# A change to a kernel

A Trainium2 kernel in raw Bass. Each change is traced through the code before it is run; then its result is given, and at the end why.

## The inputs

From the reference program:

~~~python
D_MODEL = 1024
BATCH = 1
SEQ = 512
DEPTH = 2
N_MIXERS = 2
N_POOL_GROUPS = 4
POOL_GROUP = D_MODEL // N_POOL_GROUPS
POOL_WINDOWS = (2, 4, 8, 16)
N_HEADS = 16
QK_NOPE = 64
QK_ROPE = 32
V_HEAD = 64
Q_LORA = D_MODEL // 4
KV_LORA = D_MODEL // 8
ROPE_THETA = 10000.0
D_FF = 11 * D_MODEL // 4
Q_BLOCK = 128
EPS = 1e-6
N_MOD = 9
N_POOL_LAYERS = (DEPTH + 1) // 2
N_MLA_LAYERS = DEPTH // 2
ATTN_SCALE = (QK_NOPE + QK_ROPE) ** -0.5
HEAD_DIM = 64
SB_HEADS = 8
SB_WIDTH = SB_HEADS * HEAD_DIM
NSA_HEADS = 8
NSA_KV_HEADS = 2
NSA_GROUP = NSA_HEADS // NSA_KV_HEADS
NSA_WIDTH = NSA_HEADS * HEAD_DIM
NSA_KV_WIDTH = NSA_KV_HEADS * HEAD_DIM
NSA_BRANCHES = 3
CMP_LEN = 32
CMP_STRIDE = 16
CMP_HIDDEN = 256
SEL_BLOCK = 64
SEL_TOP_N = 8
WINDOW = 512
NORM_EPS = 1e-6
FORCED_BONUS = 1e4
NEG_INF = -1e30
N_IN = 4 * SB_WIDTH + NSA_WIDTH + 6 * NSA_KV_WIDTH + NSA_BRANCHES * NSA_HEADS + NSA_WIDTH + 2 * D_MODEL
_drawn_inputs = setup_inputs
def setup_inputs(seed=0):
    out = dict(first_inputs(seed))
    for name, value in second_inputs(seed + 1).items():
        if name != "x":
            out[name + "_2"] = value
    return out
def setup_inputs(seed=0):
    import zlib
    import numpy as np
    out = dict(_drawn_inputs(seed))
    spreads = {}
    factors = {'pool_b': 3.956,
     'mla_q_norm': 6.183,
     'norm_g_2': 8.0,
     'q_norm_g_2': 8.0,
     'k_norm_g_2': 8.0,
     'cmp_pe_2': 8.0,
     'cmp_b1_2': 8.0}
    for name, (base, spread) in spreads.items():
        noise = np.random.default_rng([zlib.crc32(name.encode()), seed]).standard_normal(out[name].shape)
        drawn = base * np.exp(spread * noise) if base else spread * noise
        out[name] = __import__('jax').numpy.asarray(drawn.astype(out[name].dtype))
    for name, factor in factors.items():
        out[name] = (out[name] * factor).astype(out[name].dtype)
    return out
~~~

## The kernel

This version passes the check below. Parts that the changes do not touch are left out, as marked.

~~~python
from contextlib import ExitStack
import numpy as np
import concourse.bass as bass
from concourse import mybir
ALU = mybir.AluOpType
ACT = mybir.ActivationFunctionType
AXX = mybir.AxisListType.X
F32 = mybir.dt.float32
F32R = mybir.dt.float32r
I32 = mybir.dt.int32
P = 128
D = 1024
S = 512
NC = D // P
# ... lines 15 to 17 left out
RAW, RING, LEAD = 2, 4, 2
# ... lines 19 to 30 left out
        self.sem, self.values, self.planned, self.given = sem, {}, 0, 0
    def plan(self, *labels):
        for label in labels:
            assert label not in self.values, label
            self.planned += 1
            self.values[label] = self.planned
# ... lines 37 to 39 left out
    def at(self, label):
        return self.values[label]
    def give(self, instruction, label):
        self.given += 1
        assert self.values[label] == self.given, (label, self.values[label], self.given)
        instruction.then_inc(self.sem, 1)
# ... lines 46 to 50 left out
        self.tile, self.sem, self.count, self.free = tile, sem, 0, None
    def plan(self):
        self.count += 16
        return self.count
class Chain:
    def __init__(self, engine, sem):
        self.engine, self.sem, self.n = engine, sem, 0
# ... lines 58 to 62 left out
    def step(self, instruction):
        self.link(instruction)
        self.sync()
class Columns:
    def __init__(self):
        self.at, self.n = {}, 0
    def add(self, name, n):
        self.at[name] = self.n
# ... lines 71 to 81 left out
def kernel_program(nc, stream, ada, xT, params, consts, constsr, pool_band, mla_rope, rope_cst,
                   pos, w2, held, out, NU):
    col = param_columns()
    with ExitStack() as ctx:
        top = [(nc.sbuf_base + 63) // 64 * 64]
        def at(name, shape, dt=F32):
            size = 4 * int(np.prod(shape[1:]))
            made = nc.alloc_sbuf_tensor_at(name, shape, dt, offset=top[0])
            top[0] += (size + 31) // 32 * 32
            return made
# ... lines 92 to 103 left out
        rstd = at("rstd", [P, S])
        ta_base = top[0]
        ta = at("ta", [P, 2, S])
        tb = at("tb", [P, 2, S])
        par = at("par", [P, col.n])
        mod_base = top[0]
        mod = at("mod", [P, 18, NC])
        acol = at("acol", [P, NC])
# ... lines 112 to 116 left out
        stat = at("stat", [P, 6, 4])
# ... lines 118 to 120 left out
        h_hi = at("h_hi", [P, NC, S], F32R)
        h_lo = at("h_lo", [P, NC, S], F32R)
# ... lines 123 to 178 left out
        psum = ctx.enter_context(nc.psum_tensor("psum", [P, 8, S], F32))
# ... lines 180 to 190 left out
        hi_ready, lo_ready, lo_begun = sem("hi_ready"), sem("lo_ready"), sem("lo_begun")
# ... lines 192 to 200 left out
        sums = Signal(sem("sums"))
# ... lines 202 to 204 left out
        roots = Signal(sem("roots"))
# ... lines 206 to 209 left out
        x_ready = Signal(sem("x_ready"))
        scaled = Signal(sem("scaled"))
        part_hi = Signal(sem("part_hi"))
        h_ready = Signal(sem("h_ready"))
# ... lines 214 to 224 left out
        own = {}
        def bank(g):
            return psum[:, g % 4]
# ... lines 228 to 231 left out
        def plan_loads(first, end):
            for u in range(first, end):
# ... lines 234 to 236 left out
                slot.free = (lo_ready, u + 1)
                cur.r += 1
                cur.d += 1
        def plan_pair_load(L, j, name, slot, d, u, free):
# ... lines 241 to 243 left out
            if u is not None:
# ... lines 245 to 252 left out
        FULL = ("ffn0", ("hy", 1))
        FFNS = ("ffn0", "ffn1", "ffn2", "ffn3")
        def plan_pre(L):
            if L in FULL:
                for c in range(NC):
                    sq_ready.plan((L, "pre", c))
                    sums.plan((L, "pre", c))
                for signal in (roots, inverses, spread):
                    signal.plan((L, "pre"))
            for c in range(NC):
                scaled.plan((L, c))
                part_hi.plan((L, c))
                h_ready.plan((L, c))
        def plan_post(L):
            F = (L, "post")
            sq_ready.plan_loop(F, 2 * NC)
# ... lines 269 to 275 stand in the diff
                    signal.plan((F, which))
            for c in range(NC):
                x_ready.plan((L, c))
        def plan_ffn(L):
            u, g = own[L, "u"], own[L, "g"] = cur.u, cur.g
# ... lines 281 to 296 left out
            for j in range(PAIRS):
# ... lines 298 to 309 left out
                plan_pair_load(L, j, "a21", z, d + 2, None, (lo_ready, u + 5))
                plan_pair_load(L, j, "a22", b, d + 3, None, (lo_ready, u + 6))
                plan_pair_load(L, j, "last", w, d + 3, u + 6, (lo_ready, u + 7))
# ... lines 313 to 330 left out
        def plan_pool(L):
            own[L, "u"], own[L, "g"] = cur.u, cur.g
            plan_pre(L)
            part_hi.plan((L, "band"))
            h_ready.plan((L, "band"))
            scaled.plan((L, "columns"))
# ... lines 337 to 351 left out
        def split_hi(act, u):
            if u >= own["units"]:
                return
            tile, ready, count = source[u]
            act.wait_ge(ready, count)
            if u >= RING:
# ... lines 358 to 368 stand in the diff
                op = dve.scalar_tensor_tensor(out=w_lo[:, u % RING], in0=source[u][0], scalar=-1.0, in1=low,
                                              op0=ALU.mult, op1=ALU.subtract)
            else:
                op = dve.tensor_tensor(w_lo[:, u % RING], source[u][0], low, ALU.subtract)
            op.then_inc(lo_ready, 1)
        def low_gpsimd(pool, u):
            pool.wait_ge(hi_ready, u + 1)
            pool.tensor_tensor(w_lo[:, u % RING], source[u][0], w_hi[:, u % RING].bitcast(F32),
                               ALU.subtract).then_inc(lo_ready, 1)
        def lows_gpsimd(pool, first, end):
            pool.wait_ge(lo_ready, first)
            for u in range(first, end):
                low_gpsimd(pool, u)
        def fetch(sp, u):
            slot, free, d = home[u]
            if free is not None:
                sp.wait_ge(*free)
            sp.dma_start(slot.tile, stream[d]).then_inc(slot.sem, 16)
        def three_passes(pe, dst, weights, moving, first=True, last=True, skip=False):
# ... lines 388 to 394 left out
        def unit_blocks(u, blocks, width=P):
            s = u % RING
            return [(w_hi[:, s, b * width:(b + 1) * width], w_lo[:, s, b * width:(b + 1) * width])
                    for b in blocks]
        def chunks_of(hi, lo, ks):
            return [(hi[:, k], lo[:, k]) for k in ks]
# ... lines 401 to 407 stand in the diff
                    c = k if m < 3 else k - lag
                    if not 0 <= c < NC:
                        continue
                    if c == 0:
                        pe.wait_ge(lo_ready, u + m + 1)
                        free_bank(pe, g + m)
                    mm = three_passes(pe, bank(g + m), unit_blocks(u + m, [c]), chunks_of(h_hi, h_lo, [c]),
# ... lines 415 to 417 left out
        def dense(pe, u, g):
            pe.wait_ge(lo_ready, u + 1)
            free_bank(pe, g)
            mm = three_passes(pe, bank(g), unit_blocks(u, range(NC)), chunks_of(h_hi, h_lo, range(NC)))
# ... lines 422 to 430 left out
        def column_sums(pe, squares, b, place, first=False):
            for t in range(4):
                at_ = (4 * place + t) * WIDE
                mm = pe.matmul(psum[:, b, at_:at_ + WIDE], squares[:, t * P:(t + 1) * P], ones[:, 0:WIDE],
                               start=(first and t == 0), stop=True, skip_group_check=True)
            return mm
        def sum_columns(b, place):
            return psum[:, b, 4 * place * WIDE:4 * (place + 1) * WIDE:WIDE]
        def keep_busy(pe, b, count):
            for _ in range(count):
                pe.matmul(psum[:, b, 0:P], ident[:], ones[:], start=True, stop=True, skip_group_check=True)
        def spread_pe(pe, label, row, b):
            pe.wait_ge(inverses.sem, inverses.at(label))
            for t in range(4):
                mm = pe.matmul(psum[:, b, t * P:(t + 1) * P], stat[:, row, t:t + 1].broadcast_to((P, P)),
                               ident[:], start=(t == 0), stop=(t == 3), skip_group_check=True)
            spread.give(mm, label)
        def full_act(act, L, sources):
            for c, (src, wait) in enumerate(sources):
                if wait:
                    act.wait_ge(*wait)
                if c >= 2:
                    act.wait_ge(sums.sem, sums.at((L, "pre", c - 2)))
                sq_ready.give(act.activation(sq[:, c % 2], src, ACT.Square, scale=1.0 / 32), (L, "pre", c))
            act.wait_ge(sums.sem, sums.at((L, "pre", NC - 1)))
            roots.give(act.activation(stat[:, 3], sum_columns(4, 0), ACT.Sqrt, bias=eps[:, 0:1]), (L, "pre"))
        def full_pe(pe, L):
            for c in range(NC):
                pe.wait_ge(sq_ready.sem, sq_ready.at((L, "pre", c)))
                sums.give(column_sums(pe, sq[:, c % 2], 4, 0, first=(c == 0)), (L, "pre", c))
        def full_dve(dve, L):
            dve.wait_ge(roots.sem, roots.at((L, "pre")))
            inverses.give(dve.reciprocal(stat[:, 5], stat[:, 3]), (L, "pre"))
            if L == "ffn0":
                means_of_x(dve)
        def means_of_x(dve):
            dve.tensor_copy(stat[:, 0], sum_columns(4, 0))
        def pre_act(act, L, shift=None, between=None):
            for c in range(NC):
                act.wait_ge(scaled.sem, scaled.at((L, c)))
                if shift is None:
                    op = act.activation(h_hi[:, c], tb[:, c % 2], ACT.Copy)
                else:
                    op = act.activation(h_hi[:, c], tb[:, c % 2], ACT.Identity, bias=mod[:, shift, c:c + 1])
# ... lines 475 to 480 left out
        def scale_dve(dve, L, c, columns):
            if c >= 2:
                dve.wait_ge(h_ready.sem, h_ready.at((L, c - 2)))
# ... lines 484 to 487 left out
        def low_dve(dve, L, c, shift):
            dve.wait_ge(part_hi.sem, part_hi.at((L, c)))
            if shift is None:
                op = dve.tensor_tensor(h_lo[:, c], tb[:, c % 2], h_hi[:, c].bitcast(F32), ALU.subtract)
            else:
                op = dve.scalar_tensor_tensor(out=h_lo[:, c], in0=tb[:, c % 2], scalar=mod[:, shift, c:c + 1],
                                              in1=h_hi[:, c].bitcast(F32), op0=ALU.add, op1=ALU.subtract)
            h_ready.give(op, (L, c))
        def column_dve(dve, own_order, to, gains, index, weight=1.0):
            dve.wait_ge(mod_ready, index + 1)
            own_order.step(dve.scalar_tensor_tensor(out=to[:], in0=mod[:, index], scalar=1.0, in1=gains,
                                                    op0=ALU.add, op1=ALU.mult))
            if weight != 1.0:
                own_order.step(dve.tensor_scalar(to[:], to[:], weight, None, ALU.mult))
        def pre_dve(dve, L, columns, shift=None):
            dve.wait_ge(spread.sem, spread.at((L, "pre")))
            scale_dve(dve, L, 0, columns)
            for c in range(NC):
                if c + 1 < NC:
                    scale_dve(dve, L, c + 1, columns)
                low_dve(dve, L, c, shift)
        def post_chunk_act(act, L, n, g, y, scale=1.0 / 32, bias=0.0):
# ... lines 510 to 519 left out
            to_y, to_z = ((std[:], tb[:, 0]) if n == 0 else (ta[:, 0], ta[:, 1]) if n == NC - 1
# ... lines 521 to 525 left out
        def post_chunk_dve(dve, own_order, L, n, g, y):
# ... lines 527 to 529 left out
            if L == "pool":
                b = col.at["pool_b"] + n
                op = dve.tensor_scalar(y(n), bank(g + n), par[:, b:b + 1], pool_col[:, 0, n:n + 1],
# ... lines 533 to 539 left out
            product = dve.scalar_tensor_tensor(out=rstd[:] if n == 0 else tb[:, 1], in0=X[:, n], scalar=2.0 / D,
# ... lines 541 to 543 left out
            else:
                own_order.step(product)
                added = dve.tensor_tensor(rstd[:], rstd[:], tb[:, 1], ALU.add)
                if L != "pool" and n < NC - 1:
                    own_order.link(added)
                    dve.wait_ge(sq_ready.sem, sq_ready.at(F) + 2 * n + 2)
                    own_order.link(dve.tensor_tensor(std[:], std[:], sq[:, 0], ALU.add))
                    added = dve.tensor_tensor(tb[:, 0], tb[:, 0], sq[:, 1], ALU.add)
# ... lines 552 to 554 left out
        def post_pe(pe, L):
            F = (L, "post")
            squares, chunks = sq_ready.at(F), gathered.at(F)
            last_y, last_z = ta[:, 0], ta[:, 1]
            pe.wait_ge(gathered.sem, chunks + NC - 1)
# ... lines 560 to 581 stand in the diff
                tile = (sq, sq_odd)[n % 2]
                if n > 1:
                    pool.wait_ge(squares_added.sem, squares_added.at((F, n - 1)))
                pool.wait_ge(sq_ready.sem, sq_ready.at(F) + 2 * n + 1)
                pool.tensor_tensor(std[:], std[:], tile[:, 0], ALU.add)
                pool.wait_ge(sq_ready.sem, sq_ready.at(F) + 2 * n + 2)
                squares_added.give(pool.tensor_tensor(tb[:, 0], tb[:, 0], tile[:, 1], ALU.add), (F, n))
        def post_act(act, L, ahead):
# ... lines 590 to 610 stand in the diff
            dve.wait_ge(roots.sem, roots.at((F, "s")))
            inverses.give(dve.reciprocal(stat[:, 5], stat[:, 3]), (F, "s"))
            dve.wait_ge(spread.sem, spread.at((F, "r")))
            moved = {}
            def move(c):
                own_order.link(dve.tensor_tensor(ta[:, c % 2], y(c), psum[:, 6], ALU.mult))
# ... lines 617 to 625 stand in the diff
                if c == 0:
                    dve.wait_ge(spread.sem, spread.at((F, "s")))
                else:
# ... lines 629 to 636 stand in the diff
                return psum[:, 7, n * WIDE:n * WIDE + w]
            pe.wait_ge(value.sem, value.at("silu_c"))
            pe.wait_ge(first_loaded[0], 16)
            for k in range(BY_PE):
# ... lines 641 to 649 left out
        def first_rows_dve(dve):
# ... lines 651 to 660 left out
            def shift(k):
# ... lines 662 to 670 left out
            for k in range(NC):
                if k >= BY_PE:
                    shift(k)
# ... lines 674 to 677 left out
        def shift_dve(dve):
            b = col.at["ada_b"]
            dve.wait_ge(ada_sum, 1)
            dve.tensor_tensor(mod[:, 0], psum[:, 7, 0:NC * WIDE:WIDE], par[:, b:b + NC], ALU.add).then_inc(mod_ready, 1)
# ... lines 682 to 700 left out
        def ada_close_dve(dve, j):
            b = col.at["ada_b"]
            dve.wait_ge(ada_sum, j + 1)
            dve.tensor_tensor(mod[:, j], psum[:, 6, 0:NC], par[:, b + NC * j:b + NC * (j + 1)],
                              ALU.add).then_inc(mod_ready, 1)
        def gains(layer, sub):
            g = col.at["norm_g"] + 48 * layer + 16 * sub
            return lambda k: par[:, g + 8 * k:g + 8 * k + 8]
        POST = {"ffn0": (gains(0, 0), 2, 0.5, "pool"), "pool": (gains(0, 1), 5, 1.0, "ffn1"),
                "ffn1": (gains(0, 2), 8, 0.5, "ffn2"), "ffn2": (gains(1, 0), 11, 0.5, "mla"),
                "mla": (gains(1, 1), 14, 1.0, "ffn3"), "ffn3": (gains(1, 2), 17, 0.5, ("hy", 0))}
        PRE = {"pool": (gains(0, 1), 3), "ffn1": (gains(0, 2), 6), "ffn2": (gains(1, 0), 9),
               "mla": (gains(1, 1), 12), "ffn3": (gains(1, 2), 15)}
        def ahead(L):
            after = POST[L][3]
            return None if after == "pool" else own[after, "u"] + LEAD
        def post_columns(dve, own_order, L):
            own_gains, gate, weight, after = POST[L]
            column_dve(dve, own_order, bcol, own_gains(1), gate, weight)
            if L not in FFNS:
                next_columns(dve, own_order, L)
        def next_columns(dve, own_order, L):
            after = POST[L][3]
            if after in PRE:
                next_gains, shift = PRE[after]
                column_dve(dve, own_order, acol, next_gains(0), shift + 1)
# ... lines 727 to 736 stand in the diff
                     "ffn1": (0, 1, 1, 1, 1, 1, 1, 1, 1, 1, 2, 1, 1, 1, 1, 1, 1, 2, 1, 1, 1, 0, 0, 0)}
        DOWN_ROWS["ffn2"] = DOWN_ROWS["ffn1"]
        PAIR_CLOSES = {"ffn0": (3, 7), "ffn1": (4, 8), "ffn2": (4, 8), "ffn3": ()}
        DOWN_CLOSES_PE = {"ffn0": (6, 12, 17, 22), "ffn1": (8, 15, 22), "ffn2": (8, 15, 22), "ffn3": ()}
        DOWN_CLOSES_DVE = {"ffn0": (8, 14, 19, 23), "ffn1": (10, 17, 23), "ffn2": (10, 17, 23), "ffn3": ()}
# ... lines 742 to 761 left out
        def moving_h(odd, second):
            return list(zip(halves_of(h_hi, odd, second), halves_of(h_lo, odd, second)))
        def moving_t(x):
            return [(t_hi[:, x, k], t_lo[:, x, k]) for k in range(4)]
        def kept(name):
            return {"p1": std[:], "p5": rstd[:], "u2": sq[:, 0], "u3": sq[:, 1]}[name]
        def two(tile):
            return tile.rearrange("p (a n) -> p a n", a=2)
        def pair_pe(pe, L, j):
            u = own[L, j]
            of_a, of_b, of_c = pair_banks(j)
            def product(r, b, moving, first):
                pe.wait_ge(lo_ready, u + r + 1)
                for half in range(2):
                    mm = three_passes(pe, psum[:, b, HALF * half:HALF * half + HALF],
                                      unit_blocks(u + r, range(4 * half, 4 * half + 4)), moving,
# ... lines 778 to 808 left out
        def ffn_pe(pe, L):
            u0, g0 = own[L, "u"], own[L, "g"]
# ... lines 811 to 823 left out
            for k in range(24):
                n, m = divmod(k, 3)
                ks = range(8 * m, min(8 * m + 8, NF))
                pe.wait_ge(lo_ready, u1 + k + 1)
# ... lines 828 to 896 left out
        def ffn_act(act, L, shift):
            u0, g0 = own[L, "u"], own[L, "g"]
# ... lines 899 to 945 left out
        def up_sum_dve(dve, L, j):
            dve.wait_ge(snap.sem, snap.at((L, j, "u3")))
            joined.give(dve.tensor_tensor(sq[:, 1], sq[:, 1], rstd[:], ALU.add), (L, j, "v2"))
# ... lines 949 to 955 left out
        def pair_dve(dve, L, j):
            u, final = own[L, j], j == PAIRS - 1
            split_lo(dve, u + 3)
            if j:
                products_dve(dve, L, j - 1)
            split_lo(dve, u + 4)
# ... lines 962 to 964 left out
            split_lo(dve, u + 5)
# ... lines 966 to 970 left out
            split_lo(dve, u + 6)
# ... lines 972 to 975 left out
            split_lo(dve, u + 7)
# ... lines 977 to 979 left out
            split_lo(dve, u + 8)
# ... lines 981 to 985 left out
            split_lo(dve, u + 9)
            if final:
                a_lo_dve(dve, L, 5)
        def combine_dve(dve, L):
# ... lines 990 to 993 left out
            if L in ("ffn0", "ffn3"):
# ... lines 995 to 1009 left out
        def ffn_dve(dve, own_order, L, gains, mods):
            u0, g0 = own[L, "u"], own[L, "g"]
            if L == "ffn0":
                column_dve(dve, own_order, acol, gains(0), mods + 1)
                pre_dve(dve, L, acol, mods)
# ... lines 1015 to 1020 stand in the diff
            combine_lo_dve(dve, L, T2)
            plain_dve(dve, L, 0)
            split_lo(dve, u0 + 6)
            combine_lo_dve(dve, L, T3)
# ... lines 1025 to 1033 left out
            post_columns(dve, own_order, L)
            for k in range(24):
                if k:
                    split_lo(dve, u1 + k + LEAD)
# ... lines 1038 to 1040 left out
                if k == 22 and L == "ffn1":
                    sum_1_dve(dve, "ffn2", 0)
                if k == 21:
                    next_columns(dve, own_order, L)
                if k % 3 == 2:
                    post_chunk_dve(dve, own_order, L, k // 3, g1, y_ffn)
            follow(dve, own_order, L, y_ffn)
# ... lines 1048 to 1050 left out
                pool.wait_ge(summed.sem, summed.at((L, j, 1)))
                pool.dma_start(xr[:, 0], stream[home[L, j, "a11"][2]], accum_op=ALU.add).then_inc(added, 16)
        def ada_piece(pool, t):
            pool.wait_ge(ada_used, t - 1 - NC)
# ... lines 1055 to 1060 stand in the diff
                    ada_piece(pool, t)
                    t += 1
            for j in range(PAIRS):
                if ADA[L] and j < PAIRS - 1:
# ... lines 1065 to 1071 left out
        def ffn_sp(sp, L):
# ... lines 1073 to 1075 left out
            if L == "ffn3":
# ... lines 1077 to 1092 left out
        def pool_pe(pe, L):
            u, g = own[L, "u"], own[L, "g"]
            for group in range(4):
                pair, half = divmod(group, 2)
                s = (u + pair) % RING
                pe.wait_ge(lo_ready, u + pair + 1)
                pe.wait_ge(h_ready.sem, h_ready.at((L, 2 * group + 1)))
                ws = [tuple(w[:, s, 512 * half + 256 * k:512 * half + 256 * k + 256] for w in (w_hi, w_lo))
                      for k in range(2)]
                for t in range(4):
                    tok = slice(t * P, (t + 1) * P)
                    if half == 0:
                        free_bank(pe, g + 4 * pair + t)
                    mm = three_passes(pe, bank(g + 4 * pair + t)[:, 256 * half:256 * half + 256],
                                      [(h_hi[:, 2 * group + k, tok], h_lo[:, 2 * group + k, tok]) for k in range(2)],
# ... lines 1108 to 1111 left out
            pe.wait_ge(h_ready.sem, h_ready.at((L, "band")))
            for c in range(NC):
                free_bank(pe, g + c)
# ... lines 1115 to 1118 left out
                for t in range(4):
# ... lines 1120 to 1122 left out
                    for z in (z_hi, z_lo):
                        mm = pe.matmul(bank(g + c)[:, q0:q1], z[:, t, feat],
                                       band_hi[:, kind, c // 2, b0:b0 + q1 - q0],
                                       start=(t == 0 and z is z_hi), stop=(t == 3 and z is z_lo),
# ... lines 1127 to 1134 left out
        def pool_act(act, L, before):
            act.wait_ge(x_ready.sem, x_ready.at((before, 0)))
# ... lines 1137 to 1148 left out
            act.wait_ge(scaled.sem, scaled.at((L, "columns")))
# ... lines 1150 to 1152 left out
        def pool_dve(dve, own_order, L):
# ... lines 1154 to 1164 left out
            scaled.give(dve.tensor_tensor(pool_col[:, 2], pool_col[:, 1], par[:, b:b + NC], ALU.mult), (L, "columns"))
            dve.wait_ge(part_hi.sem, part_hi.at((L, "band")))
# ... lines 1167 to 1238 left out
        def softmax_act(act, L, A, extra):
            last = 4 * A["tasks"]
            def hi(k):
# ... lines 1242 to 1267 left out
        def softmax_dve(dve, order, L, A, extra):
# ... lines 1269 to 1288 left out
            def lo(k):
# ... lines 1290 to 1315 left out
        def evac_split_act(act, g, hi, factor=1.0):
            act.wait_ge(prod.sem, prod.at(("g", g)))
            evac_hi.give(act.activation(hi, bank(g), ACT.Copy, scale=factor), g)
        def evac_split_dve(dve, g, hi, lo, factor=1.0):
# ... lines 1320 to 1439 left out
        def mla_free(pe, g, t):
            free_bank(pe, g)
            pe.wait_ge(evac.sem, evac.at(("g", own["mla", "events"]["v", t // 2])))
# ... lines 1443 to 1459 left out
        def mla_extra(L):
            def product(pe, kind, p):
                g, u = own[L, "events"][kind, p], own[L, "unit_of"](kind, p)
                free_bank(pe, g)
                pe.wait_ge(lo_ready, u + 1)
# ... lines 1465 to 1475 left out
            def heads(kind, p):
                hi, lo = (qt_hi, qt_lo) if kind == "q" else (kt_hi, kt_lo)
# ... lines 1478 to 1545 left out
        def rope_sp(sp, L):
            for p in range(HEADS // 2):
                sp.wait_ge(h_ready.sem, h_ready.at((L, "rot", p // 2)))
# ... lines 1549 to 1557 left out
        def mla_pe(pe, L):
# ... lines 1559 to 1571 left out
            pe.wait_ge(h_ready.sem, h_ready.at((L, "cq", 1)))
            pe.wait_ge(lo_ready, u + 1)
# ... lines 1574 to 1591 left out
            for n in range(NC):
                pe.wait_ge(lo_ready, u + n + 1)
# ... lines 1594 to 1607 left out
        def split_value_act(act, label, src, hi, factor=1.0):
            act.wait_ge(scaled.sem, scaled.at(label))
            part_hi.give(act.activation(hi, src, ACT.Copy, scale=factor), label)
        def split_value_dve(dve, label, src, hi, lo):
            dve.wait_ge(part_hi.sem, part_hi.at(label))
            h_ready.give(dve.tensor_tensor(lo, src, hi.bitcast(F32), ALU.subtract), label)
        def mla_act(act, order, L):
# ... lines 1615 to 1631 left out
            for n, b, row in (("nq", 4, 1), ("nkv", 7, 3)):
                act.wait_ge(sums.sem, sums.at((L, n)))
# ... lines 1634 to 1658 left out
        def rotate_dve(dve, order, label, src, cos, sin, swapped, dst):
            order.step(dve.tensor_tensor(dst, src, cos, ALU.mult))
            dve.wait_ge(sums.sem, sums.at(label))
            order.step(dve.tensor_tensor(std[:, :dst.shape[1]], swapped, sin, ALU.mult))
            scaled.give(dve.tensor_tensor(dst, dst, std[:, :dst.shape[1]], ALU.add), label)
        def mla_dve(dve, order, L):
# ... lines 1665 to 1686 left out
            dve.wait_ge(part_hi.sem, part_hi.at((L, "rot", "k")))
# ... lines 1688 to 1695 left out
            def by_cosine(r):
                dve.wait_ge(evac.sem, evac.at(("g", g + r)))
                dve.wait_ge(h_ready.sem, h_ready.at((L, "rot", r - 2 if r >= 2 else "k")))
                order.link(dve.tensor_tensor(tb[:, r % 2], rotary(r), mrope[:, 0], ALU.mult))
            def by_sine(r):
                dve.wait_ge(sums.sem, sums.at((L, "rot", r)))
# ... lines 1702 to 1705 left out
            for first in (0, 2):
# ... lines 1707 to 1710 left out
                if first == 2:
                    dve.wait_ge(part_hi.sem, part_hi.at((L, "zeros")))
# ... lines 1713 to 1997 left out
        def stream_ready(before, c):
            if isinstance(before, tuple):
                return evac.sem, evac.at(("g", own[before, "after"] + c))
            return x_ready.sem, x_ready.at((before, c))
        def natural_pe(pe, u, g, per_unit, width, units_of, between=None):
            for m in range(units_of):
                if m and between is not None:
                    between(m)
                pe.wait_ge(lo_ready, u + m + 1)
# ... lines 2007 to 2130 left out
        def sb_dve(dve, order, L):
            def softpluses(m):
# ... lines 2133 to 2139 left out
                t, hi, lo = sb_t[:, sb_all(m)], sp_hi[:, m // 2 % 2, sb_all(m)], sp_lo[:, m // 2 % 2, sb_all(m)]
# ... lines 2141 to 2157 left out
            def out(p, phase):
                g = own[L, "sbg", p]
                if phase == 0:
                    dve.wait_ge(prod.sem, prod.at(("g", g)))
                    if p:
                        dve.wait_ge(h_ready.sem, h_ready.at((L, "ya", p - 1)))
                    dve.wait_ge(value.sem, value.at((L, "za", p)))
                    evac.give(dve.tensor_tensor(rstd[:], bank(g), za[:, p], ALU.mult), ("g", g))
                else:
                    dve.wait_ge(part_hi.sem, part_hi.at((L, "ya", p)))
# ... lines 2168 to 2180 left out
        def nsa_attention(l):
# ... lines 2182 to 2184 left out
            def run(pe, t, i, dst):
                c, side, b = parts(t)
                if t == 2 and i == 0:
                    pe.wait_ge(h_ready.sem, h_ready.at((L, "rot", 6)))
# ... lines 2189 to 2232 left out
        def merge_pe(pe, L, k):
            for x in range(MERGE_STEP * k, MERGE_STEP * (k + 1)):
# ... lines 2235 to 2237 left out
                if n == 0:
                    pe.wait_ge(lo_ready, u + 1)
# ... lines 2240 to 2265 left out
        def merge_low_dve(dve, u, part):
            columns = slice(512 * part, 512 * part + 512)
# ... lines 2268 to 2275 left out
            else:
                op.then_inc(lo_ready, 1)
        def merge_dve(dve, L, k):
# ... lines 2279 to 2285 left out
            for f in range(len(MERGE)):
                if f == 0 or MERGE[f - 1][2] != MERGE[f][2]:
                    part = k - 1 - MERGE_FIRST[f] // MERGE_STEP
                    if part in (0, 1):
                        if f == 0 and part == 0:
                            dve.wait_ge(lo_ready, own[L, "uf"] + LEAD)
                        merge_low_dve(dve, own[L, "uf"] + MERGE[f][2] + LEAD, part)
        def nsa_extra(L):
# ... lines 2294 to 2299 left out
            def add_halves_dve(dve, x):
                g, rows = own[L, "ng", x], HALVES[x % 2]
                dve.wait_ge(evac_hi.sem, evac_hi.at(g))
                if x >= 2:
                    dve.wait_ge(h_ready.sem, h_ready.at((L, "yb", x // 2 - 1)))
# ... lines 2305 to 2312 left out
            def gated_low_dve(dve, c):
                dve.wait_ge(part_hi.sem, part_hi.at((L, "yb", c)))
# ... lines 2315 to 2358 left out
        def item_act(act, l, n):
            L, g = ("hy", l), own[("hy", l), "gb"] + B_Q + n
            act.wait_ge(prod.sem, prod.at(("g", g)))
            if n >= 2:
                act.wait_ge(sums.sem, sums.at((L, "rot", n - 2)))
# ... lines 2364 to 2377 left out
        def item_sine_dve(dve, order, L, n):
            dve.wait_ge(sums.sem, sums.at((L, "rot", n)))
# ... lines 2380 to 2382 left out
        def roots_act(act, L):
            act.wait_ge(sums.sem, sums.at((L, "rot", ITEMS - 1)))
# ... lines 2385 to 2389 left out
        def inverses_dve(dve, L):
            dve.wait_ge(std_ready.sem, std_ready.at((L, "n")))
            rstd_ready.give(dve.reciprocal(rstd[0:2 * ITEMS], std[0:2 * ITEMS]), (L, "n"))
            dve.wait_ge(part_hi.sem, part_hi.at((L, "inv")))
# ... lines 2394 to 2402 left out
        def item_scale_dve(dve, order, L, n):
            if n in (2, 3):
                dve.wait_ge(h_ready.sem, h_ready.at((L, "rot", n - 2)))
# ... lines 2406 to 2419 left out
        def item_lo_dve(dve, order, L, n):
            dve.wait_ge(part_hi.sem, part_hi.at((L, "rot", n)))
# ... lines 2422 to 2443 left out
        def key_root_act(act, L):
            act.wait_ge(sums.sem, sums.at((L, "n", 6)))
# ... lines 2446 to 2460 left out
        def key_rotate_dve(dve, order, L):
# ... lines 2462 to 2464 left out
            dve.wait_ge(sums.sem, sums.at((L, "rot", 6)))
# ... lines 2466 to 2472 left out
        def key_lo_dve(dve, order, L):
            dve.wait_ge(part_hi.sem, part_hi.at((L, "rot", 6)))
# ... lines 2475 to 2480 left out
        def hybrid_pe(pe, l):
# ... lines 2482 to 2493 left out
            if l == 0:
                pe.wait_ge(part_hi.sem, part_hi.at("crr"))
# ... lines 2496 to 2505 left out
            def hidden(kv, m):
                to = g + G_H[kv]
                if m == 0:
                    pe.wait_ge(h_ready.sem, h_ready.at((L, "f", kv)))
                    free_bank(pe, to)
                v = u + B_H[kv][m]
                pe.wait_ge(lo_ready, v + 1)
# ... lines 2513 to 2541 left out
            pe.wait_ge(h_ready.sem, h_ready.at((L, "inv")))
# ... lines 2543 to 2566 left out
            pe.wait_ge(h_ready.sem, h_ready.at((L, "rot", ITEMS - 1)))
            softmax_pe(pe, L, attention, nsa_extra(L))
            u, g = own[L, "uc"], own[L, "gc"]
            early = -g % 4
            pe.wait_ge(evac.sem, evac.at(("g", own[L, "ng", 6])))
            pe.wait_ge(lo_ready, u + early // 2 + 1)
# ... lines 2573 to 2577 left out
            pe.wait_ge(h_ready.sem, h_ready.at((L, "yb", 3)))
            pe.wait_ge(gated.sem, gated.at((L, len(MERGE) - 1)))
            for n in range(NC):
                pe.wait_ge(lo_ready, u + n // 2 + 1)
# ... lines 2582 to 2588 left out
            pe.wait_ge(lo_ready, u + 1)
            free_bank(pe, g)
            for k in range(NC):
                pe.wait_ge(h_ready.sem, h_ready.at((L, "mg", k)))
# ... lines 2593 to 2596 left out
            for n in range(1, NC):
                pe.wait_ge(lo_ready, u + n + 1)
# ... lines 2599 to 2766 left out
        def hybrid_dve(dve, order, l):
# ... lines 2768 to 2776 left out
            for c in range(8):
                split_lo(dve, u + c + LEAD)
                if c < 4:
                    rows, side = SIDES[c % 2]
                    if l == 0 and c == 2:
                        dve.wait_ge(part_hi.sem, part_hi.at("crr"))
# ... lines 2783 to 2788 left out
                hi, lo = sb_keys(c - 4)
# ... lines 2790 to 2883 left out
            dve.wait_ge(h_ready.sem, h_ready.at((L, "rot", 3)))
# ... lines 2885 to 2905 left out
            def merge_lo(n):
                dve.wait_ge(part_hi.sem, part_hi.at((L, "mg", n)))
                h_ready.give(dve.scalar_tensor_tensor(out=mg_lo(n), in0=sq[:, n % 2], scalar=0.5,
                                                      in1=mg_hi[:, n].bitcast(F32), op0=ALU.mult,
                                                      op1=ALU.subtract), (L, "mg", n))
            for n in range(NC):
                dve.wait_ge(prod.sem, prod.at(("g", g + n)))
                if n >= 2:
                    dve.wait_ge(h_ready.sem, h_ready.at((L, "mg", n - 2)))
# ... lines 2915 to 2924 left out
            for n in range(NC):
                split_lo(dve, u + n + LEAD)
# ... lines 2927 to 2931 left out
        plan_ffn("ffn1")
        plan_ffn("ffn2")
        plan_mla("mla")
        plan_ffn("ffn3")
        plan_hybrid(0)
        plan_hybrid(1)
# ... lines 2938 to 2945 stand in the diff
            sp.dma_start(par[:], params).then_inc(small_loaded, 16)
            sp.dma_start(ones[:], consts[:, ONES * P:(ONES + 1) * P]).then_inc(small_loaded, 16)
            sp.dma_start(ident[:], consts[:, IDENT * P:(IDENT + 1) * P]).then_inc(small_loaded, 16)
            for k in range(4, 8):
# ... lines 2950 to 2952 left out
            for u in range(own["pool", "u"], own["ffn1", "u"]):
                fetch(sp, u)
            ffn_sp(sp, "ffn1")
            ffn_sp(sp, "ffn2")
            for u in range(own["mla", "u"], own["ffn3", "u"]):
                if u == own["mla", "wo"] + 2:
                    rope_sp(sp, "mla")
                fetch(sp, u)
            ffn_sp(sp, "ffn3")
            for u in range(own[("hy", 0), "u"], own["units"]):
# ... lines 2963 to 2968 left out
        def _(pool):
# ... lines 2970 to 2974 left out
                pool.dma_start(ada_raw[:, k], ada[first + k]).then_inc(ada_loaded[k], 16)
            for u in range(2):
                low_gpsimd(pool, u)
            ffn_pool(pool, "ffn0")
# ... lines 2979 to 2985 stand in the diff
                merge_units = own[("hy", l), "uf"] + LEAD
                lows_gpsimd(pool, first, merge_units)
                first = merge_units + MERGE_UNITS
            lows_gpsimd(pool, first, own["units"])
        @block.tensor
        def _(pe):
# ... lines 2992 to 2994 left out
            ffn_pe(pe, "ffn1")
            ffn_pe(pe, "ffn2")
            mla_pe(pe, "mla")
            ffn_pe(pe, "ffn3")
# ... lines 2999 to 3001 left out
        def _(act):
# ... lines 3003 to 3005 left out
            value.give(act.activation(silu_c[:], par[:, 0:8], ACT.Silu), "silu_c")
# ... lines 3007 to 3009 left out
            split_hi(act, 0)
            split_hi(act, 1)
            ffn_act(act, "ffn0", 0)
            pool_act(act, "pool", "ffn0")
            ffn_act(act, "ffn1", 6)
            ffn_act(act, "ffn2", 9)
            mla_act(act, order, "mla")
            ffn_act(act, "ffn3", 15)
            hybrid_act(act, order, 0, "ffn3")
            hybrid_act(act, order, 1, ("hy", 0))
        @block.vector
        def _(dve):
# ... lines 3022 to 3030 left out
            dve.wait_ge(lo_ready, 2)
            ffn_dve(dve, order, "ffn0", gains(0, 0), 0)
            pool_dve(dve, order, "pool")
            ffn_dve(dve, order, "ffn1", gains(0, 2), 6)
            ffn_dve(dve, order, "ffn2", gains(1, 0), 9)
            mla_dve(dve, order, "mla")
            ffn_dve(dve, order, "ffn3", gains(1, 2), 15)
            hybrid_dve(dve, order, 0)
            hybrid_dve(dve, order, 1)
def mla_units(units, blocks, w_in, w_uq, w_uk, w_uv, w_o):
# ... lines 3041 to 3046 left out
    queries = units(blocks(nope))
    keys = units(w_uk.reshape(P, 8, P).transpose(1, 0, 2))
    values = w_uv.reshape(1, P, UNIT)
    return [units(latents), units(blocks(rope)), queries[:1], keys, values, queries[1:],
            units(blocks(w_o))]
def hybrid_units(units, blocks, w_in, cmp_w1, w_up_a, w_up_b, w_out):
# ... lines 3053 to 3106 left out
        first, end = np.maximum(pos - w // 2, 0), np.minimum(pos + w // 2, S)
# ... lines 3108 to 3123 left out
def kernel(x, c, ada_w, ada_b, norm_g, ffn_w_in, ffn_w_out, pool_w, pool_b, pool_scale, mla_w_in,
# ... lines 3125 to 3135 left out
    def units(b):
# ... lines 3137 to 3144 left out
        first = units(np.stack([gate, up], 1)[:2])
# ... lines 3146 to 3159 left out
    def columns(v):
# ... lines 3161 to 3186 left out
~~~

## The check

Each version is built for the chip and then run in the instruction-level simulator with its race detector on. The run must end, and the outputs must be finite and agree with the reference within bounds. A version can fail by a data race, a semaphore race, a deadlock, NaN or inf, wrong values, a read of memory that it has not written, or a refusal by the build. The simulator fills memory that was never written with NaN and refuses most reads of bytes that still belong to an earlier tile. The race detector takes semaphore waits and drains, with what follows from them, as order. Queue order serves between TensorE's matmuls and transposes, except in the row-tile case below; on another engine it does not order a compute instruction's write after an earlier compute instruction's read, whatever the distance. It also counts as data races, when nothing orders them, two engines on one PSUM bank and 32-partition quadrant, reads included; two matmuls from different row tiles of one tiling mode into one bank and quadrant; and two Pool instructions in which different Q7 cores both read or both write the same 16 partitions, the cores being counted from each operand's start partition. A wait on an engine's compute instruction covers its earlier compute instructions. Most reads of SBUF or PSUM bytes last written under another tensor's name are refused, padding included.

## Change 1, to the kernel above

~~~diff
--- before.py
+++ after.py
@@ -269,7 +269,7 @@
             gathered.plan_loop(F, NC)
             if L == "pool":
                 squares_added.plan(*[(F, n) for n in range(1, NC - 1)])
-            sums.plan((F, "y"), (F, "z"))
+            sums.plan((F, "y"), (F, "z"), (F, "xy"))
             means.plan(F)
             for which in ("r", "s"):
                 for signal in (roots, inverses, spread):
@@ -358,11 +358,9 @@
                 act.wait_ge(prod.sem, prod.at(("u", u - RING)))
             act.activation(w_hi[:, u % RING], tile, ACT.Copy,
                            scale=-1.0 if u in negated else 1.0).then_inc(hi_ready, 1)
-        def split_lo(dve, u, early=False):
-            if not early and (own["by_gpsimd"] <= u < own["ffn3", "u"] + LEAD or u >= own["by_gpsimd_2"] - LEAD):
+        def split_lo(dve, u):
+            if (own["by_gpsimd"] <= u < own["ffn3", "u"] + 2 * LEAD or u >= own["by_gpsimd_2"]):
                 return
-            if u == own["ffn3", "u"] + LEAD:
-                dve.wait_ge(lo_ready, u)
             dve.wait_ge(hi_ready, u + 1)
             low = w_hi[:, u % RING].bitcast(F32)
             if u in negated:
@@ -401,7 +399,18 @@
         def free_bank(pe, g):
             pe.wait_ge(evac.sem, evac.at(("g", g - 4)))
         def dense_first(pe, L, u, g, units, lag=4):
-            for k in range(NC + lag):
+            early = range(min(units, 3))
+            pe.wait_ge(part_hi.sem, part_hi.at((L, 0)))
+            for m in early:
+                pe.wait_ge(lo_ready, u + m + 1)
+                free_bank(pe, g + m)
+                hi, lo = unit_blocks(u + m, [0])[0]
+                pe.matmul(bank(g + m), hi, h_hi[:, 0], start=True, stop=False)
+                pe.matmul(bank(g + m), lo, h_hi[:, 0], start=False, stop=False)
+            pe.wait_ge(h_ready.sem, h_ready.at((L, 0)))
+            for m in early:
+                pe.matmul(bank(g + m), unit_blocks(u + m, [0])[0][0], h_lo[:, 0], start=False, stop=False)
+            for k in range(1, NC + lag):
                 if k < NC:
                     pe.wait_ge(h_ready.sem, h_ready.at((L, k)))
                 for m in range(units):
@@ -560,22 +569,22 @@
             if L == "pool":
                 pe.wait_ge(squares_added.sem, squares_added.at((F, NC - 2)))
             column_sums(pe, std[:], 4, 0, first=True)
-            column_sums(pe, tb[:, 0], 7, 1, first=True)
+            column_sums(pe, tb[:, 0], 7, 0, first=True)
             pe.wait_ge(sq_ready.sem, squares + 2 * NC - 1)
             sums.give(column_sums(pe, last_y, 4, 0), (F, "y"))
             pe.wait_ge(sq_ready.sem, squares + 2 * NC)
-            column_sums(pe, last_z, 7, 1)
+            sums.give(column_sums(pe, last_z, 7, 0), (F, "z"))
             pe.wait_ge(gathered.sem, chunks + NC)
-            sums.give(column_sums(pe, rstd[:], 7, 0), (F, "z"))
+            sums.give(column_sums(pe, rstd[:], 5, 0, first=True), (F, "xy"))
             spread_pe(pe, (F, "r"), 2, 6)
-            keep_busy(pe, 5, 8)
-            spread_pe(pe, (F, "s"), 5, 5)
             after = POST[L][3]
             first = own[after, "ga"] if after in FULL or after == ("hy", 0) else own[after, "g"]
             for g in range(first, first + 4):
                 pe.wait_ge(sq_ready.sem, squares + 2 * NC)
                 free_bank(pe, g)
-            keep_busy(pe, first % 4, 20)
+            keep_busy(pe, first % 4, 2)
+            spread_pe(pe, (F, "s"), 5, 5)
+            keep_busy(pe, first % 4, 20 if after == "pool" else 6)
         def add_squares_gpsimd(pool, L):
             F = (L, "post")
             for n in range(1, NC - 1):
@@ -590,21 +599,24 @@
             F = (L, "post")
             act.wait_ge(sums.sem, sums.at((F, "y")))
             roots.give(act.activation(stat[:, 1], sum_columns(4, 0), ACT.Sqrt, bias=eps[:, 0:1]), (F, "r"))
-            if ahead is not None:
+            if ahead is not None and L != "mla":
                 split_hi(act, ahead)
             act.wait_ge(means.sem, means.at(F))
             roots.give(act.activation(stat[:, 3], stat[:, 0], ACT.Sqrt, bias=eps[:, 0:1]), (F, "s"))
+            if L == "mla":
+                split_hi(act, ahead)
             if ahead is not None:
                 split_hi(act, ahead + 1)
-        def post_dve(dve, own_order, L, y, after, columns, shift, ahead):
+        def post_dve(dve, own_order, L, y, after, columns, shift):
             F = (L, "post")
             dve.wait_ge(roots.sem, roots.at((F, "r")))
             inverses.give(dve.reciprocal(stat[:, 2], stat[:, 1]), (F, "r"))
             dve.wait_ge(inverses.sem, inverses.at((F, "r")))
             dve.wait_ge(sums.sem, sums.at((F, "z")))
             t = stat[:, 4]
-            own_order.step(dve.tensor_tensor(t, stat[:, 2], sum_columns(7, 1), ALU.mult))
-            own_order.step(dve.tensor_tensor(t, t, sum_columns(7, 0), ALU.add))
+            own_order.step(dve.tensor_tensor(t, stat[:, 2], sum_columns(7, 0), ALU.mult))
+            dve.wait_ge(sums.sem, sums.at((F, "xy")))
+            own_order.step(dve.tensor_tensor(t, t, sum_columns(5, 0), ALU.add))
             own_order.step(dve.tensor_tensor(t, t, stat[:, 2], ALU.mult))
             own_order.step(dve.tensor_tensor(t, t, stat[:, 0], ALU.add))
             means.give(dve.tensor_scalar(stat[:, 0], t, 0.0, None, ALU.max), F)
@@ -617,9 +629,8 @@
                 moved[c] = own_order.n
             move(0)
             for c in range(NC):
-                if c + 1 < NC:
-                    if c >= 1:
-                        dve.wait_ge(x_ready.sem, x_ready.at((L, c - 1)))
+                if 2 <= c < NC - 1:
+                    dve.wait_ge(x_ready.sem, x_ready.at((L, c - 1)))
                     move(c + 1)
                 dve.wait_ge(own_order.sem, moved[c])
                 x_ready.give(dve.tensor_tensor(X[:, c], X[:, c], ta[:, c % 2], ALU.add), (L, c))
@@ -629,8 +640,8 @@
                     low_dve(dve, after, c - 1, shift)
                 dve.wait_ge(x_ready.sem, x_ready.at((L, c)))
                 scale_dve(dve, after, c, columns)
-                if ahead is not None and c in (1, 3):
-                    split_lo(dve, ahead + c // 2, early=True)
+                if c < 2:
+                    move(c + 1)
             low_dve(dve, after, NC - 1, shift)
         def shift_pe(pe):
             def column(n, w):
@@ -727,10 +738,10 @@
         def follow(dve, own_order, L, y):
             after = POST[L][3]
             if after in PRE:
-                post_dve(dve, own_order, L, y, after, acol, PRE[after][1], ahead(L))
+                post_dve(dve, own_order, L, y, after, acol, PRE[after][1])
             else:
                 g = col.at["norm_g_2"]
-                post_dve(dve, own_order, L, y, after, par[:, g:g + 8], None, ahead(L))
+                post_dve(dve, own_order, L, y, after, par[:, g:g + 8], None)
         ADA = {"ffn0": range(2, 8), "ffn1": range(8, 13), "ffn2": range(13, 18), "ffn3": ()}
         FIRST_ROWS = {"ffn0": 2, "ffn1": 0, "ffn2": 0}
         DOWN_ROWS = {"ffn0": (0, 1, 1, 1, 1, 1, 1, 2, 1, 1, 2, 2, 1, 2, 1, 2, 2, 1, 2, 1, 2, 0, 0, 0),
@@ -1015,6 +1026,7 @@
                 split_lo(dve, u0 + 2)
                 split_lo(dve, u0 + 3)
             combine_dve(dve, L)
+            dve.wait_ge(lo_ready, u0 + 4)
             split_lo(dve, u0 + 4)
             split_lo(dve, u0 + 5)
             sum_2_dve(dve, L, 0)
@@ -1055,6 +1067,8 @@
             pool.dma_start(ada_raw[:, t % 2], ada[t]).then_inc(ada_loaded[t % 2], 16)
         def ffn_pool(pool, L):
             add_weights(pool, L, 0)
+            if L in ("ffn1", "ffn2"):
+                lows_gpsimd(pool, own[L, "u"] + LEAD, own[L, "u"] + 2 * LEAD)
             t = ADA[L][0] * NC + 2 if ADA[L] else 18 * NC
             if ADA[L]:
                 for _ in range(FIRST_ROWS[L]):
@@ -2938,8 +2952,8 @@
         last = ("hy", 1)
         assert cur.d == NU, (cur.d, NU)
         own["units"] = cur.u
-        own["by_gpsimd"] = own["mla", "u"] + 2 * LEAD
-        own["by_gpsimd_2"] = own[("hy", 0), "u"] + 2 * LEAD
+        own["by_gpsimd"] = own["mla", "u"] + LEAD
+        own["by_gpsimd_2"] = own[("hy", 0), "u"] + LEAD
         block = ctx.enter_context(nc.Block())
         @block.sync
         def _(sp):
@@ -2979,7 +2993,7 @@
             add_squares_gpsimd(pool, "pool")
             ffn_pool(pool, "ffn1")
             ffn_pool(pool, "ffn2")
-            lows_gpsimd(pool, own["by_gpsimd"], own["ffn3", "u"] + LEAD)
+            lows_gpsimd(pool, own["by_gpsimd"], own["ffn3", "u"] + 2 * LEAD)
             ffn_pool(pool, "ffn3")
             first = own["by_gpsimd_2"]
             for l in range(2):
~~~

### Trace

1. The hunks in order.
- H1: `sums` plans a third label `(F, "xy")`.
- H2: `split_lo` loses `early` and its wait on `lo_ready`; skipped ranges move.
- H3: `dense_first` peels chunk 0 for units m < 3, on `bank(g + m)`, `h_hi[:, 0]`, `h_lo[:, 0]`; loop starts at k = 1.
- H4: `post_pe`: z sums to bank 7 place 0, xy sums to bank 5; `keep_busy` moves to `first % 4`; spread "s" into bank 5 follows the `free_bank` waits.
- H5: `post_act` delays `split_hi(ahead)` for mla.
- H6: `post_dve` reads banks 7 and 5, waits "xy".
- H7: `move` order; early `split_lo` removed.
- H8: `follow` drops `ahead`.
- H9: `ffn_dve` waits `lo_ready >= u0 + 4`.
- H10: `ffn_pool` runs lows u0+2, u0+3 for ffn1, ffn2.
- H11, H12: GpSimd ranges widen.

2. `sums` labels. Given in order y, z, xy, as planned. The assert in `give` holds.

3. Bank 7. "z" is now given on the `last_z` sums, and TensorE writes nothing further to bank 7 in `post_pe`. The Trainium skill, PSUM page, says matmuls complete in program order, so the wait on "z" covers the earlier sum of `tb[:, 0]`. The VectorE read is ordered.

4. Bank 5. Written with `first=True`, read after "xy", overwritten by spread "s" after `inverses (F, "s")`, which is a later VectorE instruction than the read; that wait covers it. Earlier reader of bank 5: `scale_dve` of the previous spread, before the `gathered` increments on VectorE that `post_pe` waits on. `pair_banks` is left out; bank 5 was already first written in `post_pe` after the same `gathered` wait (`keep_busy(pe, 5, 8)`), so only the "r" inverses wait no longer precedes it.

5. Can the moved `free_bank` waits hold spread "s" for ever? They wait on `evac` of groups `first - 4 .. first - 1`, produced before `post_dve`, in the chunk evacuation. If `first` were `"ga"` with groups of the following layer before it, evacuation would come later; the plan is left out. VectorE needs spread "s" at c = 0, so this is an open dependency, not a shown cycle.

6. `move` order, NC = 8. Before the loop: move(0) writes `ta[:, 0]`.
- c = 0: add X0 reads `ta[:, 0]`, waits spread "s", waits `x_ready(0)`, scale 0, move(1) writes `ta[:, 1]`.
- c = 1: `moved[1]` exists; add X1, wait `x_ready(1)`, scale 1, move(2) writes `ta[:, 0]`; its reader, add X0, is covered by `x_ready(0)`.
- c = 2: wait `x_ready(1)`, move(3) writes `ta[:, 1]`; add X2.
- c = 6: wait `x_ready(5)`, move(7). c = 7: no move, add X7.
Every move runs once and before its add. TensorE's reads of `last_y`, `last_z` in `ta` precede spread "r", awaited before move(0). Does VectorE reading bank 6 in move(1) meet another engine? Spread "r" is complete, and moves up to 7 already ran during this phase.

7. `dense_first` accumulation. For m < 3: hi·hi with `start=True`, lo·hi, then hi·lo; three distinct banks, so no start clears another group. For k ≥ 1, c = k ≥ 1. For m ≥ 3, c = k − 4 = 0 at k = 4, which keeps its waits. `three_passes` and the `first=` argument are left out; with c ≥ 1 they ran as continuation already. `h_hi[:, 0]` is covered by `part_hi (L, 0)`, `h_lo[:, 0]` by `h_ready (L, 0)`. The `keep_busy` writes are ordered by TensorE queue order.

8. Who produces each `lo` unit? `lo_ready` is a counter raised by two engines, so order matters.
- ffn0: VectorE waits 2, does u0+2, u0+3; the new wait u0+4 is met by its own increments.
- pool: `ahead("ffn0")` is None, nothing changes.
- ffn1, ffn2: GpSimd does u0+2, u0+3 after `lo_ready >= u0 + 2`. The printed `split_lo(u0 + 2)` and `(u0 + 3)` are indented deeper than `combine_dve`, under `if L == "ffn0":`. Earlier these units came from the early split in `post_dve`, so a second unconditional split would have double-counted; they do not run for ffn1. VectorE waits u0+4 before its next increment.
- mla to ffn3 u+3: GpSimd, after `lo_ready >= mla u + 2`; VectorE resumes at u0+4 behind H9's wait.
- hybrid: GpSimd from u+2, apart from the merge units, which `merge_low_dve` does on VectorE; `split_lo` skips `u >= by_gpsimd_2`, the same bound, since the old `- LEAD` on `2 * LEAD` equals it. ffn3's down loop ends at u1 + 23 + 2, the next layer's u+1.
Coverage has no gap and no double.

9. GpSimd queue order. In ffn1: `add_weights(L, 0)`, which waits `summed (L, 0, 1)`, precedes the lows. If that sum came after VectorE's wait u0+4 there would be a cycle. For ffn2, `sum_1_dve(dve, "ffn2", 0)` runs at k = 22 of ffn1, before. For ffn1 and ffn3 the producing line is left out. For ffn3 the lows precede `ffn_pool`, so if its sum 1 runs inside `ffn_dve` it has no cycle; the exclusion of ffn3 from H10 fits that. For ffn1 the sum probably runs in `pool_dve` or inside the hidden lines; undecided. `add_squares_gpsimd("pool")` comes earlier and needs no lows. Lows for mla follow `ffn_pool("ffn2")`, whose ada pieces wait on uses within ffn2.

10. Write of `w_lo[u % 4]` by GpSimd over unit u−4. It waits `hi_ready >= u + 1`; `split_hi` waited `prod ("u", u - RING)`. Ordered transitively. GpSimd write over VectorE's earlier write follows the same chain. `low_gpsimd` ignores `negated`; membership is left out, and units 0, 1 and the ffn3 leads already use this path. The new units are the plain first units, not pair loads.

11. Deadlock through `post_act`. `split_hi(ahead)` waits the raw load, whose slot is freed by `lo_ready`, and `prod` of the unit four earlier, finished before `post_pe`. With mla, loads depend on GpSimd progress only through earlier units. TensorE's early wait `lo_ready >= u + 3` needs unit u+2: `split_hi` in `post_act`, then GpSimd, independent of VectorE's `post_dve` except after mla, where `split_hi(ahead)` first waits `means`, which `post_dve` gives before it waits spread "s". `split_hi(ahead + 1)` precedes `pre_act` on ScalarE and needs nothing later.

12. Semaphore race on `lo_ready`. GpSimd's first increment follows its wait on u0+2, reached only by earlier VectorE increments; VectorE's next follows u0+4. Consecutive GpSimd increments come from one queue. Each threshold names one increment.

13. Weighing. No certain fault is shown. Open points: ffn1's `summed` producer and the `"ga"` evacuations (deadlock), then bank 5's earlier readers (race). The riskiest new access is the xy write into bank 5, closed by `pe.wait_ge(gathered.sem, chunks + NC)` before it and by the `inverses (F, "s")` wait before its overwrite. The forecast is a pass.

Verdict before the run: it passes the check (chance of passing: 66 in 100).

### Result

The version passed the check. It also gave the right result on a Trainium2 chip.

## Why change 1 passed

A near version failed with a data race:

~~~text
PsumBankConflict: PSUM bank conflict (core 0): Activation READ(psum) and the earlier PE WRITE(psum) both use PSUM bank 4, partitions 0-31, and nothing orders them: the earlier instruction is PE instruction #2440 and engine Activation is only synchronized with PE instructions through #2432.
Prior Instruction I-4530 :  PE Matmult out=[dt.float32@psum_set+2496:[[4096, 128], [1, 64]]] in=[dt.float32@ones_70_set:[[128, 128], [1, 64]], dt.float32@rstd_57_set+384:[[512, 128], [1, 128]]] start_tensor_calc=False stop_tensor_calc=True tile_size=(128, 128) tile_position=(0, 0)  update:S[sums]++1
[cut]
~~~

From that version to this one:

~~~diff
--- before.py
+++ after.py
@@ -576,8 +576,6 @@
             sums.give(column_sums(pe, last_z, 7, 0), (F, "z"))
             pe.wait_ge(gathered.sem, chunks + NC)
-            sums.give(column_sums(pe, rstd[:], 4, 1), (F, "xy"))
+            sums.give(column_sums(pe, rstd[:], 5, 0, first=True), (F, "xy"))
             spread_pe(pe, (F, "r"), 2, 6)
-            keep_busy(pe, 5, 2)
-            spread_pe(pe, (F, "s"), 5, 5)
             after = POST[L][3]
             first = own[after, "ga"] if after in FULL or after == ("hy", 0) else own[after, "g"]
@@ -585,4 +583,6 @@
                 pe.wait_ge(sq_ready.sem, squares + 2 * NC)
                 free_bank(pe, g)
+            keep_busy(pe, first % 4, 2)
+            spread_pe(pe, (F, "s"), 5, 5)
             keep_busy(pe, first % 4, 20 if after == "pool" else 6)
         def add_squares_gpsimd(pool, L):
@@ -617,5 +617,5 @@
             own_order.step(dve.tensor_tensor(t, stat[:, 2], sum_columns(7, 0), ALU.mult))
             dve.wait_ge(sums.sem, sums.at((F, "xy")))
-            own_order.step(dve.tensor_tensor(t, t, sum_columns(4, 1), ALU.add))
+            own_order.step(dve.tensor_tensor(t, t, sum_columns(5, 0), ALU.add))
             own_order.step(dve.tensor_tensor(t, t, stat[:, 2], ALU.mult))
             own_order.step(dve.tensor_tensor(t, t, stat[:, 0], ALU.add))
~~~

The tightest place is the bank chosen for the xy sums in `post_pe`. TensorE issues `column_sums(pe, rstd[:], ...)` after it has signalled `(F, "y")` and `(F, "z")`, while other engines read those results. ScalarE reads `sum_columns(4, 0)` after waiting only on `(F, "y")`. VectorE reads `sum_columns(7, 0)` after waiting only on `(F, "z")`. Neither wait covers the later xy matmuls.

The rule comes from the check and from the Trainium skill, "PSUM — Partial Sum Buffer": two engines on one bank and 32-partition quadrant collide even at different columns.

The near version wrote `column_sums(pe, rstd[:], 4, 1)`. The message names that write: I-4530, operands `rstd` and `ones`, bank 4, updating `sums`. It is PE instruction #2440, and Activation is synchronized only through #2432. The message is cut before it prints the reader, but the count fits the first Sqrt in `post_act`: four z matmuls and four xy matmuls follow the one that gives `(F, "y")`, and 2440 − 8 = 2432.

The passing line `column_sums(pe, rstd[:], 5, 0, first=True)` avoids banks 4 and 7. The same diff moves `keep_busy(pe, 5, 2)` to `first % 4`, behind the `free_bank` waits; left on bank 5, it would write over these sums. VectorE reads bank 5 after `sums.at((F, "xy"))`. `spread_pe(pe, (F, "s"), 5, 5)` overwrites it only after `inverses.at(label)`, given by a later VectorE instruction. Before the change, the `rstd` sums went to bank 7 and carried the `(F, "z")` signal themselves, so VectorE's wait covered them.

The trace in hindsight. Step 4 decided it: the xy sums have their own bank, read after "xy" and overwritten after the "s" inverse. Step 3 cleared bank 7. The trace never asked why bank 4 was unusable during ScalarE's read.

Step 4 is right in "first written in `post_pe` ... (`keep_busy(pe, 5, 8)`), so only the "r" inverses wait no longer precedes it". That call followed both the wait on `chunks + NC`, which remains, and the "r" inverses wait in `spread_pe`, which now comes after the xy sums.

Steps 4, 5, 7, 9 and 10 rested on left-out lines or a guess. The pass settles the deadlock doubts of steps 5 and 9 for the runs made.

To carry over. When a matmul group is moved to another PSUM bank, or a signal is moved ahead of it, list every other engine that reads or writes that bank and check that its wait covers the moved matmuls or, for an earlier read or write, that TensorE's wait before them covers it. Different columns of one bank and quadrant give no protection.
